# A change to a kernel

A Trainium2 kernel in Tile. Each change is traced through the code before it is run; then its result is given, and at the end why.

## The inputs

From the reference program:

~~~python
D_MODEL = 1024
BATCH = 1
SEQ = 512
DEPTH = 2
GRID_W = 64
CTX_LEN = 256
N_MIXERS = 2
N_CONV_LAYERS = (DEPTH + N_MIXERS - 1) // N_MIXERS
N_ATTN_LAYERS = DEPTH // N_MIXERS
HEAD_DIM = 128
N_HEADS = D_MODEL // HEAD_DIM
N_KV_HEADS = N_HEADS // 4
GQA_GROUP = N_HEADS // N_KV_HEADS
QKV_DIM = (N_HEADS + 2 * N_KV_HEADS) * HEAD_DIM
ROPE_THETA = 10000.0
ROPE_FREQS = HEAD_DIM // 4
Q_BLOCK = 128
D_FF = 2816
CONV_WIDTH = 3
N_SUBLAYERS = 3
N_MOD = 3
NORM_EPS = 1e-6
MACARON_WEIGHT = 0.5
kernel_name = "hybrid_conv_gqa_macaron_dit"
_drawn_inputs = setup_inputs
def setup_inputs(seed: int = 0) -> dict:
    key = jax.random.key(seed)
    ks = jax.random.split(key, 20)
    d, f = D_MODEL, D_FF
    nrm = jax.random.normal
    return {
        "x": nrm(ks[0], (BATCH, SEQ, d), jnp.float32),
        "c": nrm(ks[1], (BATCH, d), jnp.float32),
        "ctx": nrm(ks[2], (BATCH, CTX_LEN, d), jnp.float32),
        "c_ctx": nrm(ks[3], (d,), jnp.float32),
        "ada_w": nrm(ks[4], (DEPTH, d, N_SUBLAYERS * N_MOD * d), jnp.float32) * (0.5 * d ** -0.5),
        "ada_b": nrm(ks[5], (DEPTH, N_SUBLAYERS * N_MOD * d), jnp.float32) * 0.02,
        "norm_g": 1.0 + 0.02 * nrm(ks[6], (DEPTH, N_SUBLAYERS, d), jnp.float32),
        "final_g": 1.0 + 0.02 * nrm(ks[7], (d,), jnp.float32),
        "ffn_w_in": nrm(ks[8], (DEPTH, 2, d, 2 * f), jnp.float32) * d ** -0.5,
        "ffn_w_out": nrm(ks[9], (DEPTH, 2, f, d), jnp.float32) * f ** -0.5,
        "conv_w_in": nrm(ks[10], (N_CONV_LAYERS, d, 3 * d), jnp.float32) * d ** -0.5,
        "conv_w": nrm(ks[11], (N_CONV_LAYERS, CONV_WIDTH, d), jnp.float32) * CONV_WIDTH ** -0.5,
        "conv_w_out": nrm(ks[12], (N_CONV_LAYERS, d, d), jnp.float32) * d ** -0.5,
        "attn_w_qkv": nrm(ks[13], (N_ATTN_LAYERS, d, QKV_DIM), jnp.float32) * d ** -0.5,
        "attn_q_g": 1.0 + 0.02 * nrm(ks[14], (N_ATTN_LAYERS, HEAD_DIM), jnp.float32),
        "attn_k_g": 1.0 + 0.02 * nrm(ks[15], (N_ATTN_LAYERS, HEAD_DIM), jnp.float32),
        "attn_w_o": nrm(ks[16], (N_ATTN_LAYERS, N_HEADS * HEAD_DIM, d), jnp.float32) * (N_HEADS * HEAD_DIM) ** -0.5,
    }
def setup_inputs(seed=0):
    import zlib
    import numpy as np
    out = dict(_drawn_inputs(seed))
    spreads = {}
    factors = {'ctx': 5.278, 'norm_g': 4.064, 'final_g': 2.861, 'attn_q_g': 8.0, 'attn_k_g': 8.0}
    for name, (base, spread) in spreads.items():
        noise = np.random.default_rng([zlib.crc32(name.encode()), seed]).standard_normal(out[name].shape)
        drawn = base * np.exp(spread * noise) if base else spread * noise
        out[name] = __import__('jax').numpy.asarray(drawn.astype(out[name].dtype))
    for name, factor in factors.items():
        out[name] = (out[name] * factor).astype(out[name].dtype)
    return out
~~~

## The kernel

This version passes the check below. Parts that the changes do not touch are left out, as marked.

~~~python
import numpy as np
from contextlib import ExitStack, contextmanager
import concourse.bass as bass
import concourse.tile as tile
from concourse import mybir
from concourse._compat import with_exitstack
from concourse.masks import make_identity
F32 = mybir.dt.float32
F32R = mybir.dt.float32r
BF16 = mybir.dt.bfloat16
AF = mybir.ActivationFunctionType
ALU = mybir.AluOpType
AX = mybir.AxisListType
PSUM = bass.MemoryType.PSUM
P = 128
D = 1024
KC = D // P
F = 2816
FC = F // P
NL = 512
NX = 256
NT = NL + NX
NH = NT // 2
# ... lines 24 to 30 left out
FFN_PARTS = (2, 4, 4, 4, 4, 4)
LAST_PARTS = (3, 3, 4, 4, 4, 4)
FFN_DIRECT, CONV_DIRECT, BOOT_DIRECT, LAST_DIRECT = 2, 3, 3, 3
# ... lines 34 to 40 left out
BOTH = ((0, NL), (NL, NX))
HALVES = ((0, NL // 2), (NL // 2, NL // 2))
LAST = ((0, 384), (384, 128))
TOKENS = ((0, NH), (NH, NH))
# ... lines 45 to 51 left out
PRODUCTS = {"M1": ("A11", "B11", "A"), "M2": ("A12", "B21", "B"), "M3": ("S4", "B22", "C"), "M4": ("A22", "T4", "A"),
            "M5": ("S1", "T1", "C"), "M6": ("S2", "T2", "A"), "M7": ("S3", "T3", "A")}
T_SLOTS = {"B11": (0, 1), "B21": (2, 3), "B12": (4, 5), "T4": (4, 5), "T1": (6, 7), "B22": (8, 9), "T2": (10, 11), "T3": (12, 13)}
LAST_T_SLOTS = {**T_SLOTS, "T1": (12, 13), "T3": (6, 7)}
F_SLOTS = {(0, 0): 12, (1, 0): 13, (0, 1): 10, (1, 1): 11}
LAST_F_SLOTS = {**F_SLOTS, (0, 0): 6, (1, 0): 7}
# ... lines 58 to 60 left out
WARM = (26, 3, 6)
# ... lines 62 to 66 left out
def segments(off, n):
    out = []
    if off < NL:
        out.append((LAT, off, min(off + n, NL) - off))
    if off + n > NL:
        out.append((CTX, max(off, NL), off + n - max(off, NL)))
    return out
def product_order(count, parts, direct, boot=False):
    ends = {}
    at = 0
# ... lines 77 to 80 left out
    def done(c):
        if c in ends:
            order.append((ends[c], "out"))
# ... lines 84 to 93 left out
    for c in range(direct + 1, count):
        order += [(c, "M1"), (c, "M2"), (c - 1, "M7"), (c, "M5"), (c, "M6"), (c - 1, "M4")]
        if c == count - 1:
            order.append((c, "M7"))
        order.append((c - 1, "M3"))
        done(c - 1)
    order += [(count - 1, "M4"), (count - 1, "M3")]
    done(count - 1)
    return order
@with_exitstack
def backbone(ctx: ExitStack, tc: tile.TileContext, a: dict, out: bass.AP):
# ... lines 105 to 107 left out
    xp = ctx.enter_context(tc.tile_pool(name="xp", bufs=1))
    tmp = ctx.enter_context(tc.tile_pool(name="tmp", bufs=4))
    wp = ctx.enter_context(tc.tile_pool(name="wp", bufs=3))
# ... lines 111 to 121 left out
    def ptile(name, shape=(P, 512)):
        pool, tag = bank[name]
        return pool.tile(list(shape), F32, name=f"ps_{name}", tag=tag)
    packed = ctile("packed", [P, sum(n for _, n in VECTORS)])
    nc.sync.dma_start(packed, a["vectors"])
    vec, at = {}, 0
# ... lines 128 to 148 left out
    def slot(n, shape, name, dt=F32R):
        return xp.tile([P, *shape], dt, name=name, tag=f"T{n}")
# ... lines 151 to 156 left out
    def raw_add(src, shape, users):
        raws.append((src, shape, users))
# ... lines 159 to 163 left out
            t = wp.tile([P, D], F32, name=f"raw{n}", tag="raw", bufs=RAWS)[:, : u * k * P]
# ... lines 165 to 169 left out
    def raw_used(n):
        raw_tiles[n][1] -= 1
        if not raw_tiles[n][1]:
            raw_tiles.pop(n)
# ... lines 174 to 194 left out
    def w_fill(most=1 << 30):
        end = state["next"] + most
        while state["next"] < min(len(stream), end):
# ... lines 198 to 209 left out
            ready.append((where, dst))
# ... lines 211 to 215 left out
    def w_get(most=1 << 30):
# ... lines 217 to 220 left out
        taken.append(where)
# ... lines 222 to 230 left out
    def add_plain(raw, u, ks, where=None, event=None):
# ... lines 232 to 234 left out
        stream.append((event, where, ks.stop - ks.start, make))
# ... lines 236 to 241 left out
    def add_out(w, k0, npart, held=None, key="", events=(None, None), extra=None, event=None):
# ... lines 243 to 251 left out
    def add_products(key, sources, order, parts, direct, out_w, held, home=None):
        raw = {}
# ... lines 254 to 261 left out
        for c, m in order:
            if m == "first":
                for q in range(4):
                    for cc in range(direct):
                        stream.append((None, home(cc, q), 4, None))
# ... lines 267 to 282 left out
    def add_product(g, u, m):
# ... lines 284 to 308 left out
        stream.append((None, None, 4, make))
    ffn_order = {boot: product_order(FC, FFN_PARTS, BOOT_DIRECT if boot else FFN_DIRECT, boot) for boot in (False, True)}
    last_order = product_order(FC, LAST_PARTS, LAST_DIRECT)
# ... lines 312 to 315 left out
    def starts(parts):
        out = [0]
        for n in parts:
            out.append(out[-1] + n)
        return out
    def o_place(g, m):
        if g == 0:
            return None, "late" if m >= 4 else None
        if m < 4:
            return ("home", ("o", m)), "late"
# ... lines 326 to 328 left out
    def w_list():
        f0 = starts(LAST_PARTS)
# ... lines 331 to 337 left out
        ffn_products(0, 0, lambda c, q: ("home", ("late", 3 * q + c)) if 3 * q + c >= GRANULES else None)
# ... lines 339 to 354 left out
        add_products("f12", sources, last_order, LAST_PARTS, LAST_DIRECT, lambda p: (a["ffn_w_out"][3], f0[p], LAST_PARTS[p]), LAST_HELD)
# ... lines 356 to 360 left out
    def ada_setup(bp):
# ... lines 362 to 368 left out
        boot_tiles["sums"] = bp.tile([P, 4, 2], F32, name="ads", tag="ads")
# ... lines 370 to 376 left out
    def ada_direct(n, loaded):
        ps = ptile("B")
# ... lines 379 to 386 left out
        pt = ptile("S" if n == 4 else "B", (P, 4, P))
        for j in range(4):
            pe.transpose(pt[:, j, :], row[:, j * P : (j + 1) * P], boot_tiles["ident"])
        yield
        sums = boot_tiles["sums"]
        dve.tensor_reduce(out=sums, in_=pt.rearrange("p j (g c) -> p j c g", g=4)[:, :, :2, :], axis=AX.X, op=ALU.add)
        if n < 4:
            ks = slice(2 * n, 2 * n + 2)
            dve.tensor_tensor(out=mods[0][:, 0:2, ks, :], in0=sums.rearrange("p (m k) v -> p m k v", m=2), in1=ada_b[:, 0, 0:2, ks].unsqueeze(3).to_broadcast((P, 2, 2, 2)), op=ALU.add)
            dve.scalar_tensor_tensor(out=scl[:, ks, :], in0=mods[0][:, 1, ks, :], scalar=1.0, in1=norm_g[:, 0, 0, ks].unsqueeze(2).to_broadcast((P, 2, 2)), op0=ALU.add, op1=ALU.mult)
            if n == 3:
                ada_done.update((0, hm) for hm in range(4))
        else:
            ks = slice(4 * (n - 4), 4 * (n - 4) + 4)
            dve.tensor_tensor(out=mods[0][:, 2, ks, :], in0=sums, in1=ada_b[:, 0, 2, ks].unsqueeze(2).to_broadcast((P, 4, 2)), op=ALU.add)
# ... lines 402 to 404 left out
    def ada_next(n):
        if n < ahead["limit"]:
            i, m, k, c0 = ada_blocks[n]
            pool, tag = (tmp, "r") if ahead["key"] == "c01" else (ahead["pool"], "aw")
            w = ada_loaded[n] = pool.tile([P, HALF], F32, name=f"aw{i}_{m}_{k}_{c0}", tag=tag, bufs=ADA_DEPTH[ahead["key"]])
            nc.sync.dma_start(w, a["ada_t"][i, m, k, :, c0 : c0 + HALF])
    def ada_block(n, v, nv):
        while n not in ada_loaded:
            ada_next(ada_freed.pop(0))
# ... lines 414 to 419 left out
        if v == nv - 1:
            ada_loaded.pop(n)
            ada_freed.append(n + ADA_DEPTH[ahead["key"]])
            if k == KC - 1 and c0:
                ada_done.update({(i, 2 * m), (i, 2 * m + 1)})
# ... lines 425 to 433 left out
    def ada_list():
        vectors = [(i, m) for i in range(2) for m in range(9) if i or m > 2]
        t0 = 0
        for key, t1 in ADA_BY.items():
            first = len(ada_blocks)
            tasks = ada_tasks[key] = []
            for c0 in (0, HALF):
                if c0:
                    tasks += [lambda: rows_load(HALF)] + [rest] * 8 + [rows_silu] + [rest] * 3
                for i, m in vectors[t0:t1]:
                    nv = mod_groups(i, m)
                    for k in range(KC):
                        tasks += [lambda n=len(ada_blocks), v=v, nv=nv: ada_block(n, v, nv) for v in range(nv)]
                        ada_blocks.append((i, m, k, c0))
            ada_range[key] = first, len(ada_blocks)
            t0 = t1
    def bg_start(key, pool, slots):
        tasks = ada_tasks.pop(key, [])
        pace.update(tasks=tasks, steps=len(tasks), done=0, now=0, slots=slots, total=sum(slots.values()))
        if tasks:
            ahead.update(pool=pool, key=key, start=ada_range[key][0], limit=ada_range[key][1])
    def bg(at):
        while ada_freed:
            ada_next(ada_freed.pop(0))
# ... lines 458 to 466 left out
        pace["now"] += pace["slots"].get(at, 0)
        due = min(pace["steps"], -(-pace["steps"] * pace["now"] // pace["total"]))
# ... lines 469 to 492 left out
    def preload_ln_exp():
        tc.keep_in_program_order(act.preload_act_table_set(LN_EXP))
    def rsqrt(r, ps, rows, n, dim):
        y = tmp.tile([P, NL], F32, name="y", tag="t")[:rows, :n]
        act.activation(y, ps, AF.Ln, scale=1.0 / dim)
# ... lines 498 to 507 left out
    def rstd_of(th, tl, n, dim, r):
        ps = ptile("S")[:, :n]
        pe.matmul(ps, ones_r, th, start=True, stop=False)
        pe.matmul(ps, ones_r, tl, start=False, stop=True)
# ... lines 512 to 544 left out
    H_SLOTS = {"full": ((0, 1, 2, 3), (4, 5, 8, 9), 2, NT), "lat": ((0, 1, 2), (3, 6, 7), 3, NL)}
    def norm_steps(i, s, grp, rs, layout):
        off, n = grp
        his, los, per, width = H_SLOTS[layout]
        late = []
        def low():
            m, t = late.pop()
            shifted_low(hl[m][:, off : off + n], hh[m][:, off : off + n], i, s, grp, m, t)
        def step(m):
            if off == 0 and m % per == 0:
                h2 = slot(his[m // per], [per, width], f"h{m}")
                l2 = slot(los[m // per], [per, width], f"hl{m}")
                for q in range(min(per, KC - m)):
                    hh[m + q], hl[m + q] = h2[:, q, :], l2[:, q, :]
            t = scaled(grp, rs[0], m)
            shifted(hh[m][:, off : off + n], i, s, grp, m, t)
            if late:
                low()
            late.append((m, t))
            if m == KC - 1:
                low()
        return [lambda m=m: step(m) for m in range(KC)]
    lay = dict(n=NH, tokens=TOKENS, groups=BOTH, total=NT, T=T_SLOTS, F=F_SLOTS)
    T, full = {}, {}
    region = []
    def in_order():
        region.append(ExitStack())
        region[0].enter_context(tc.manual_schedule(engines=BOOT_ORDERED))
    def free_order():
        region.pop().close()
    def t_tiles(name):
        T[name] = [slot(n, [4, lay["n"]], f"t{name}{z}") for n, z in zip(lay["T"][name], "hl")]
    def t_split(name, src, ks):
        split(T[name][0][:, ks], T[name][1][:, ks], src[:, ks])
# ... lines 579 to 585 left out
    def opening(i, s):
        one, two = lay["tokens"]
# ... lines 588 to 590 left out
        def normed(half, tok, p):
            if p == 0:
                full[half, tok] = slot(lay["F"][half, tok], [4, lay["n"]], f"f{half}{tok}", F32)
            off, n = lay["tokens"][tok]
            m = 4 * half + PAIRS[p].start
            dve.tensor_tensor(out=full[half, tok][:, PAIRS[p]], in0=xs(slice(m, m + 2), off, n), in1=rs[lay["tokens"][tok]].unsqueeze(1).to_broadcast((P, 2, n)), op=ALU.mult)
        def modulated(half, tok, p, mode=None):
            off, n = lay["tokens"][tok]
            for k in range(PAIRS[p].start, PAIRS[p].stop):
                m = 4 * half + k
                for v, o, w in segments(off, n):
                    at = full[half, tok][:, k, o - off : o - off + w]
# ... lines 603 to 607 left out
        def parted(half, tok, p, which="both"):
# ... lines 609 to 611 left out
            hi, lo = T[name][0][:, PAIRS[p]], T[name][1][:, PAIRS[p]]
            src = full[half, tok][:, PAIRS[p]]
# ... lines 614 to 617 left out
        def entered(m, which):
            half, k = divmod(m, 4)
            at = full[half, 0][:, k]
            if k == 0 and which == "hi":
                t_tiles(f"B{half + 1}1")
            hi, lo = (t[:, k] for t in T[f"B{half + 1}1"])
# ... lines 624 to 628 left out
                act.activation(at, at, AF.Identity, scale=scale, bias=shift)
                act.activation(hi, at, AF.Copy)
            else:
                dve.tensor_tensor(out=lo, in0=at, in1=hi.bitcast(F32), op=ALU.subtract)
        def minus(o, x, y, p):
            dve.tensor_tensor(out=o[:, PAIRS[p]], in0=x[:, PAIRS[p]], in1=y[:, PAIRS[p]], op=ALU.subtract)
        def sums(which, p):
            if which == "T1":
                minus(full[0, 0], full[0, 1], full[0, 0], p)
            elif which == "T2":
# ... lines 639 to 649 stand in the diff
                t_tiles(which)
            t_split(which, full[which] if which in full else full[0, 0], PAIRS[p])
        def squares(tok, ms):
            for m in ms:
                sq_add(m, lay["tokens"][tok])
        def parts(tok):
            rs["parts", tok] = norm_parts(lay["tokens"][tok])
        def root(tok):
            rstd(lay["tokens"][tok], rs["parts", tok])
        def start():
            full.clear()
# ... lines 661 to 663 left out
        return dict(evict=evict, start=start, squares=squares, parts=parts, root=root, normed=normed, entered=entered, modulated=modulated, parted=parted, sums=sums, sum_parted=sum_parted)
    def mm3(ps, wh, wl, xh, xl, first, last, **kw):
        pe.matmul(ps, wh, xh, start=first, stop=False, **kw)
        pe.matmul(ps, wh, xl, start=False, stop=False, **kw)
        pe.matmul(ps, wl, xh, start=False, stop=last, **kw)
    def banks(grp, count, own=False):
        off, n = grp
        got = []
        tag = "A" if off == 0 else "B"
        if n > 256 or own:
            return [ptile(tag) for _ in range(count)]
        for c in range(0, count, 2):
            t = ptile(tag, (P, 2, 256))
# ... lines 677 to 686 stand in the diff
        off, n = grp
        up = list(zip(units, ps))
        order = [(k, q) for k in range(KC) for q in up] if interleave else [(k, q) for q in up for k in range(KC)]
        for q, (k, (unit, p)) in enumerate(order):
            hook = hooks.get(q, mid if 2 * q == len(order) else None)
            if hook:
                hook()
            wh, wl = unit[k // 4]
            mm3(p[:, :n], wh[:, k % 4, :], wl[:, k % 4, :], hh[k][:, off : off + n], hl[k][:, off : off + n], k == 0, k == KC - 1)
    def w_units(count):
        return [[w_get(), w_get()] for _ in range(count)]
    pending = []
    gates = []
    def settle():
        while pending:
            pending.pop(0)()
# ... lines 703 to 709 stand in the diff
                mm3(ps[u][:, :n], wh[:, f, :], wl[:, f, :], gh[f][:, off : off + n], gl[f][:, off : off + n], f == 0, f == npart - 1)
            if gates:
                gates.pop()()
            for m, p in zip(ms, ps):
                for v, o, w in segments(off, n):
                    x = xs(m, o, w)
                    dve.scalar_tensor_tensor(out=x, in0=p[:, o - off : o - off + w], scalar=gat[:, m, v : v + 1], in1=x, op0=ALU.mult, op1=ALU.add)
        held = []
        major = width == 3
        for m0 in range(0, KC, width):
            ms = range(m0, min(m0 + width, KC))
            units = [w_get() for _ in ms]
            if after:
                run(passes[0], ms, units, major)
                held.append((ms, units))
                for m in ms:
                    sq_add(m, passes[0])
                if m0 < KC // 2 <= m0 + width:
                    preload_ln_exp()
# ... lines 729 to 731 left out
            else:
                for grp in groups:
                    run(grp, ms, units, major)
                    major = False
                    yield
                w_done()
            major = False
        if after:
            in_order()
            steps = iter(after(passes[0], norm_parts(passes[0])))
# ... lines 742 to 744 left out
            for j in range(0, KC, n2):
                ms, units = zip(*flat[j : j + n2])
                run(passes[1], ms, units, False)
                for what, n in behind.get(j, ()):
                    if what == "norm":
                        for _ in range(n):
                            for step in [next(steps, None)]:
                                if step:
                                    step()
# ... lines 754 to 756 left out
            for step in steps:
                step()
            w_done()
            held_tiles.clear()
            pending.extend(after(passes[1], norm_parts(passes[1])))
# ... lines 762 to 765 left out
    def out_close(gh, gl, npart, op):
        one, two = lay["tokens"]
        def run(grp, ms, units, major=False):
            off, n = grp
            ps = out_banks(grp, len(ms))
            todo = [(f, u) for f in range(npart) for u in range(len(ms))] if major else [(f, u) for u in range(len(ms)) for f in range(npart)]
            for f, u in todo:
                wh, wl = units[u]
                mm3(ps[u][:, :n], wh[:, f, :], wl[:, f, :], gh[f][:, off : off + n], gl[f][:, off : off + n], f == 0, f == npart - 1)
            for m, p in zip(ms, ps):
                for v, o, w in segments(off, n):
                    x = xs(m, o, w)
                    dve.scalar_tensor_tensor(out=x, in0=p[:, o - off : o - off + w], scalar=gat[:, m, v : v + 1], in1=x, op0=ALU.mult, op1=ALU.add)
        in_order()
        held = []
        for m0 in range(0, KC, 3):
            ms = range(m0, min(m0 + 3, KC))
            units = [w_get(2) for _ in ms]
            run(one, ms, units, m0 == 0)
            held += zip(ms, units)
            op["squares"](0, ms)
            if m0 == 3:
                preload_ln_exp()
# ... lines 789 to 795 left out
        for m, unit in held:
            run(two, [m], [unit])
            for name, *args in behind.get(m, ()):
# ... lines 799 to 801 left out
    def attention_close(old, new, units, op):
        one, two = lay["tokens"]
# ... lines 804 to 810 left out
        for m in range(KC):
            fresh.append(w_get(0))
            add_heads(one, m, [(fresh[m], new)], out_banks(one, 1)[0])
# ... lines 814 to 818 left out
        for m in range(KC):
            unit, where = units[m]
            add_heads(two, m, [(unit, old), (fresh[m], new)], out_banks(two, 1)[0])
            taken.extend(where)
            w_done()
            for name, *args in behind.get(m, ()):
# ... lines 825 to 827 left out
    def add_heads(grp, m, sources, ps):
        off, n = grp
        todo = [(*unit, oh[f], ol[f], f) for unit, (oh, ol) in sources for f in range(4)]
        for q, (wh, wl, xh, xl, f) in enumerate(todo):
            mm3(ps[:, :n], wh[:, f, :], wl[:, f, :], xh[:, off : off + n], xl[:, off : off + n], q == 0, q == len(todo) - 1)
        if gates:
            gates.pop()()
        x = xs(m, off, n)
        dve.scalar_tensor_tensor(out=x, in0=ps[:, :n], scalar=gat[:, m, 0:1], in1=x, op0=ALU.mult, op1=ALU.add)
    OPENING = {(0, 0): [("squares", 1, [7])], (0, 2): [("parts", 1)], (2, 0): [("root", 1)],
               (2, 1): [("normed", 0, 1, 0), ("modulated", 0, 1, 0, "short"), ("parted", 0, 1, 0, "hi"), ("normed", 0, 1, 1)],
               (2, 2): [("modulated", 0, 1, 1, "short"), ("parted", 0, 1, 0, "lo"), ("parted", 0, 1, 1, "hi"), ("normed", 1, 1, 0)],
               (2, 3): [("modulated", 1, 1, 0, "short"), ("parted", 0, 1, 1, "lo"), ("parted", 1, 1, 0, "hi"), ("normed", 1, 1, 1)],
               (3, 0): [("modulated", 1, 1, 1, "short"), ("parted", 1, 1, 0, "lo"), ("parted", 1, 1, 1, "hi")],
# ... lines 842 to 848 stand in the diff
                    op[name](*args)
            return go
# ... lines 851 to 858 stand in the diff
        return hooks
    def out_phase(*args):
        for _ in out_steps(*args):
            pass
    def gated(gp, count, width, per, tags):
        got = []
        for z in "hl":
            chunks = []
            for f in range(0, count, per):
                t = gp.tile([P, per, width], F32R, name=f"g{z}{f}", tag=tags(z, f // per))
                chunks += [t[:, q, :] for q in range(per)]
            got.append(chunks)
        return got
    behind_outs = []
    def products(gp, key, order, parts, direct, chunk, straight, out_args, after, passes, hooks, hold):
        live = {}
        boot = hooks.get("boot")
        at = starts(parts)
        total = at[-1]
        pairs = [0]
        begin, end = 10 if key == "c01" else 12, 7 * (total - 2 - direct) - 1
        slots, count = {}, 0
        for c, m in order:
            if m == "out":
                if begin <= count <= end:
                    slots.update({(count, 1 + q): OUT_WEIGHT[q % 2] for q in range(6)})
            elif c >= direct:
                count += 1
                if begin <= count <= end:
                    slots[count, 0] = 1
        bg_start(key, stage["aw"], slots)
        traced_products = 0
        def first_half():
            grains = [[] for _ in range(direct)]
            for q in range(4):
                for c in range(direct):
                    grains[c].append(w_get(0))
            mark = taken[:]
            taken.clear()
            banks_of = [[ptile(t, (P, NH)) for t in "AC"] for _ in range(direct)]
# ... lines 899 to 904 left out
            def run_k(m, c):
                kh, k = divmod(m, 4)
                xh, xl = T[f"B{kh + 1}1"]
# ... lines 908 to 914 left out
            for c in range(direct):
                evictions.append(lambda c=c: straight(c, 0, banks_of[c]))
        def directly(n, c, m):
# ... lines 918 to 921 left out
            if kh not in st["taken"]:
                mark = len(taken)
                st[kh] = [w_get(0) for _ in range(2)]
                st["taken"][kh] = taken[mark:]
                del taken[mark:]
            if kh == 0:
                st["ps", half] = [ptile(t, (P, lay["n"])) for t in ("BS" if pairs[0] == (0 if boot else 3) else "AC")]
                pairs[0] += 1
            xh, xl = T[f"B{kh + 1}{half + 1}"]
            for k in range(4):
                for (wh, wl), ps in zip(st[kh], st["ps", half]):
                    mm3(ps, wh[:, k, :], wl[:, k, :], xh[:, k, :], xl[:, k, :], kh == 0 and k == 0, kh == 1 and k == 3)
                if (n, k) in hooks:
                    hooks[n, k]()
                if k == 2 and half:
                    w_fill(1)
            st["used"][kh] = st["used"].get(kh, 0) + 1
# ... lines 939 to 941 left out
            if kh == 1:
                evictions.append(lambda ps=st["ps", half]: straight(c, half, ps))
                if n not in hold:
                    evict()
        def product(c, m):
            st = live.setdefault(c, {})
            _, tname, tag = PRODUCTS[m]
            first = m in ("M1", "M2", "M5")
            if first:
                st[tag] = ptile(tag, (P, lay["n"]))
            ps = st[tag]
            wh, wl = w_get()
            th, tl = T[tname]
# ... lines 955 to 957 left out
            if c == total - 1:
                traced.add((key, m))
            if m == "M1":
                st["g1"] = qp.tile([P, lay["n"]], F32, name="g1", tag="g1", bufs=2)
# ... lines 962 to 964 left out
            elif m == "M5":
                st["c22"] = qp.tile([P, lay["n"]], F32, name="c22", tag="c22", bufs=2)
                act.activation(st["c22"], ps, AF.Copy)
            elif m == "M6":
                st["g2"] = qp.tile([P, lay["n"]], F32, name="g2", tag="g2", bufs=2)
# ... lines 970 to 976 left out
            else:
                dve.tensor_tensor(out=st["g2"], in0=ps, in1=st["g2"], op=ALU.add)
                chunk(c, "c12", st)
                live.pop(c)
        steps = [n for n, (c, m) in enumerate(order) if m != "out" and c < direct]
        for n, (c, m) in enumerate(order):
            if m == "out":
                last = c == len(parts) - 1
                if last and after == "final":
                    out_last(*out_args(c), gp)
                elif last and isinstance(after, dict):
                    out_close(*out_args(c), after)
                else:
                    steps_of = out_steps(lay["groups"], passes, *out_args(c), after if last else None, out_banks, 3)
                    for q, _ in enumerate(steps_of):
                        bg((traced_products, 1 + q))
                    if n in hooks:
                        hooks[n]()
# ... lines 995 to 1003 left out
            if n in hooks and m != "out":
                hooks[n]()
            if n == steps[-1]:
                free_order()
    def ffn(gp, i, s, after, passes, hooks, parts=FFN_PARTS, order=ffn_order[False], direct=FFN_DIRECT, hold=(1, 3)):
        st_g = {}
        at = starts(parts)
        part = {f: p for p in range(len(parts)) for f in range(at[p], at[p + 1])}
        key = f"f{i}{s}"
        def g_of(f):
            p = part[f]
            if p not in st_g:
                st_g[p] = gated(gp, parts[p], lay["total"], 2, lambda z, q: f"G{'hl'.index(z) * 2 + q}")
            return [x[f - at[p]] for x in st_g[p]]
        def chunk(f, what, st):
            if what == "c11":
                act.activation(st["g1"], st["g1"], AF.Silu)
            elif what == "c21":
# ... lines 1022 to 1024 left out
                split(gh[:, : lay["n"]], gl[:, : lay["n"]], g1)
            elif what == "c12":
# ... lines 1027 to 1032 left out
                split(gh[:, lay["n"] :], gl[:, lay["n"] :], g2)
        def straight(f, half, ps):
            if f == half == 0:
                gates.append(lambda: gate_vec(i, s, True))
            off, n = lay["tokens"][half]
            t = qp.tile([P, lay["n"]], F32, name="gd", tag="c22" if f == 2 else f"g{1 + half}", bufs=2)
# ... lines 1039 to 1049 left out
            else:
                behind_outs.append(lambda: list(parts_of_g()))
        def out_args(p):
            gh, gl = st_g.pop(p)
            return gh, gl, parts[p]
        products(gp, key, order, parts, direct, chunk, straight, out_args, after, passes, hooks, hold)
    def conv(gp, i, s, after, passes, hooks):
        st_z, us = {}, {}
        def z_of(j):
            p = j // 4
            if p not in st_z:
                st_z[p] = gated(gp, 4, NT, 2, lambda z, q: f"G{'hl'.index(z) * 2 + q}")
# ... lines 1062 to 1101 left out
        def straight(c, half, ps):
# ... lines 1103 to 1111 left out
            else:
                if half == 0:
                    gates.append(lambda: gate_vec(i, s, False))
                for j in range(2):
                    gate_out(j, half, ps[j])
        def out_args(p):
            zh, zl = st_z.pop(p)
            return zh, zl, 4
        with tc.tile_pool(name="conv", bufs=1) as cp:
            products(gp, "c01", conv_order, (6, 6), CONV_DIRECT, chunk, straight, out_args, after, passes, hooks, (1, 3))
    def attention(gp, i, s, after):
        isq = HD ** -0.5
        kh, kl = ([gp.tile([P, NT], F32R, name=f"k{z}{g}", tag=f"k{z}{g}") for g in range(KVH)] for z in "hl")
        vh, vl = ([gp.tile([P, 6, HD], F32R, name=f"v{z}{g}", tag=f"v{z}{g}") for g in range(KVH)] for z in "hl")
        rq = gp.tile([P, 4, HEADS], F32, name="rq", tag="rq")
        nrq = gp.tile([P, 4, HEADS], F32, name="nrq", tag="nrq")
        qf = []
        ident = gp.tile([P, P], F32, name="ident", tag="ident")
        make_identity(nc, ident)
        for u in range(2):
            homes["o", u] = lambda n, u=u: gp.tile([P, 2, D // 2], F32R, name=n, tag=f"wo{u}")
        for u, tags in ((2, ("kh0", "kl0")), (3, ("vh0", "vl0")), (4, ("th", "tl"))):
            homes["o", u] = lambda n, tags=tags: [gp.tile([P, D // 2], F32R, name=f"{n}{t}", tag=t) for t in tags]
        part_tiles[:] = (gp, "th"), (gp, "tl")
        with psum(B=2, S=1, Q=1), ExitStack() as core:
# ... lines 1137 to 1141 left out
            pq = ptile("Q")
# ... lines 1143 to 1166 left out
            def q_head(p, h):
                if h % 2 == 0:
                    pair = gp.tile([P, 2, NL], F32, name=f"qs{h}", tag=f"wo{h // 2 % 2}")
# ... lines 1170 to 1177 left out
                        pe.matmul(pq[32 * g : 32 * g + 32, :], pick[:, 1 - row : 33 - row], squares[4 * row + g], start=(row == 0), stop=(row == 1), tile_position=(0, 32 * g), skip_group_check=True)
                return post
            lat, cxt = BOTH
            heads = []
            def behind(n):
                work = {}
                def step(j):
                    if j:
                        work["post"]()
                    if j < n:
# ... lines 1188 to 1194 stand in the diff
                if not qf:
                    for q in range(0, HEADS, 3):
                        t = slot((6, 7, 10)[q // 3], [3, NL], f"qf{q}", F32)
                        qf.extend(t[:, c, :] for c in range(min(3, HEADS - q)))
                project(lat, unit, [p], hooks=behind(n))
                w_done()
                heads.append(lambda: q_head(p, h))
            def k_project(grp, n):
                ps = banks(grp, 2, own=(grp is lat))
                project(grp, wk, ps, interleave=(grp is lat), hooks=behind(n))
# ... lines 1205 to 1220 left out
            wv = [w_get() for _ in range(4)]
            def value_chunk(sc, count=0):
                post = heads.pop(0)() if count else None
                p = ptile("B", (P, 2, 256))[:, 0, :]
                ts = slice(sc * P, (sc + 1) * P)
                for k in range(KC):
                    if post and k == KC // 2:
                        post()
                        post = heads.pop(0)() if count > 1 else None
# ... lines 1230 to 1242 left out
            sums = tmp.tile([P, NL], F32, name="r8", tag="r", bufs=2)
            act.activation(sums, pq, AF.Copy)
            value_chunk(2)
            pt = ptile("S", (P, 4, P))
            for b in range(4):
                pe.transpose(pt[:, b, :], sums[:, b * P : (b + 1) * P], ident)
            each = tmp.tile([P, 4, HEADS], F32, name="each", tag="each", bufs=1)
            dve.tensor_scalar_add(each.rearrange("p b (c g) -> p b c g", g=4), pt.rearrange("p b (g c) -> p b c g", g=4)[:, :, :2, :], EPS * HD)
# ... lines 1251 to 1255 left out
            def o_tiles(g):
                got = []
                for n in ((4, 5, 8), (11, 12, 13))[g]:
                    t = slot(n, [3, NL], f"o{n}")
                    got += [t[:, c, :] for c in range(3)]
                return got[:4], got[4:8]
            early.close()
            bank["T"], bank["O"] = bank["B"], bank["Q"]
            cp = core.enter_context(tc.tile_pool(name="core", bufs=2))
            core.enter_context(psum(C=2))
            gates.append(lambda: gate_vec(i, s, False))
            st = {"turns": 0}
            def scores(h, blk):
                g = h // 4
                if blk == 0:
                    qh = tmp.tile([P, NL], F32R, name="qh", tag="r", bufs=2)
                    ql = gp.tile([P, NL], F32R, name="ql", tag=("th", "tl")[h % 2])
# ... lines 1273 to 1276 left out
                sc = ptile("C", (P, 1024))[:, :NT]
# ... lines 1278 to 1286 left out
                act.activation(pr, sc, AF.Exp, bias=sm[:, 1:2], scale=rq[:, blk, h : h + 1], accum_out=sm[:, 2:3])
                dve.reciprocal(sm[:, 3:4], sm[:, 2:3])
                if blk % 2:
                    act.activation(pr, pr, AF.Copy, scale=sm[:, 3:4])
                else:
                    dve.tensor_scalar_mul(pr, pr, sm[:, 3:4])
                return pr
            def turn(h, blk, pr):
                half, qq = divmod(blk, 2)
                if qq == 0:
                    st["p"] = [slot(2 * half + z, [6, 2 * P], f"p{z}") for z in range(2)]
# ... lines 1298 to 1304 stand in the diff
                    split(ph[:, *at], pl[:, *at], pt)
                return ph, pl
            def values(h, half, ph, pl):
                g = h // 4
                if half == 0:
                    st["po"] = ptile("O", (P, 2, 2 * P))
                    if h % 4 == 0:
                        st["o", g] = o_tiles(g)
                p = st["po"][:, half, :]
                oh, ol = st["o", g]
                for c in range(6):
# ... lines 1316 to 1321 left out
            def add_first(m):
                mark = len(taken)
                unit = w_get(0)
                units.append((unit, taken[mark:]))
                del taken[mark:]
                add_heads(HALVES[0], m, [(unit, st["o", 0])], ptile("A"))
# ... lines 1328 to 1330 left out
            ready.append(scores(*blocks[1]))
# ... lines 1332 to 1334 left out
            for n, (h, blk) in enumerate(blocks):
                if n + 2 < len(blocks):
                    ready.append(scores(*blocks[n + 2]))
                if n == 4:
                    traced.add("late")
                if n == 27:
                    traced.add("turned")
                if n == 16:
                    bank["A"] = bank["S"]
                if n in FILLS:
                    w_fill(1)
                p = turn(h, blk, ready[n])
                ready[n] = None
                next(work, None)
                if blk % 2:
                    work = values(h, blk // 2, *p)
                    if n > 16:
                        add_first((n - 17) // 2)
            for _ in work:
# ... lines 1354 to 1360 stand in the diff
        one, two = LAST
        held, roots = [], {}
        ones = gp.tile([P, P], F32, name="ones", tag="ones")
        eps = gp.tile([P, two[1]], F32, name="epsw", tag="epsw")
        dve.memset(ones, 1.0)
        dve.memset(eps, EPS * D / P)
        def run(grp, ms, units):
            off, n = grp
            if n > 256:
                ps = out_banks(grp, len(ms))
            else:
                pair = out_banks(grp, 1)[0].rearrange("p (u n) -> p u n", u=2)
                ps = [pair[:, u] for u in range(len(ms))]
            for (wh, wl), p in zip(units, ps):
                for f in range(npart):
                    mm3(p[:, :n], wh[:, f, :], wl[:, f, :], gh[f][:, off : off + n], gl[f][:, off : off + n], f == 0, f == npart - 1)
            for m, p in zip(ms, ps):
                x = xs(m, off, n)
                dve.scalar_tensor_tensor(out=x, in0=p[:, :n], scalar=gat[:, m, 0:1], in1=x, op0=ALU.mult, op1=ALU.add)
# ... lines 1380 to 1383 left out
        def scaled(grp, m, count, queue):
            off, n = grp
            x = x_all[:, m : m + count, off : off + n]
            dve.tensor_tensor(out=x, in0=x, in1=roots[grp].unsqueeze(1).to_broadcast((P, count, n)), op=ALU.mult)
            queue.dma_start(out[m : m + count, :, off : off + n].rearrange("m p n -> p m n"), x)
        for m0 in range(0, KC, 2):
            ms = range(m0, m0 + 2)
            units = [w_get() for _ in ms]
            held.append((ms, units))
            run(one, ms, units)
# ... lines 1394 to 1396 left out
            if m0 == 2:
                preload_ln_exp()
        in_order()
        parts = norm_parts(one)
        sums = ptile("S")[:, : two[1]]
        squares = {}
        def add_squares(ms):
            for m in ms:
                pe.matmul(sums, ones, squares[m], start=(m == 0), stop=False)
        for ms, units in held:
            run(two, ms, units)
            if ms[0] == 2:
                root = ptile("A")[:, : one[1]]
# ... lines 1410 to 1415 left out
            for m in ms:
                squares[m] = gp.tile([P, two[1]], F32, name="sq", tag="sq", bufs=4)
# ... lines 1418 to 1422 left out
        pe.matmul(sums, ones, eps, start=False, stop=True)
# ... lines 1424 to 1427 left out
        rsqrt(roots[two], sums, P, two[1], D)
# ... lines 1429 to 1433 left out
    def then(i, s, layout):
        def go(grp, parts):
# ... lines 1436 to 1440 left out
            return [lambda: rs.append(norm_rstd(grp, *parts))] + norm_steps(i, s, grp, rs, layout)
        return go
    with tc.tile_pool(name="apool", bufs=1) as apool, tc.tile_pool(name="g0", bufs=1) as gp, tc.tile_pool(name="qp", bufs=1) as qp, psum(A=3, B=1, C=3, S=1):
# ... lines 1444 to 1448 left out
        def run(steps, n=1):
            for _ in range(n):
                next(steps, None)
        @contextmanager
        def aw_pool():
            with tc.tile_pool(name="aw", bufs=1) as stage["aw"]:
                yield
        with tc.tile_pool(name="boot", bufs=1) as bp:
# ... lines 1457 to 1459 left out
            for n, make in ((8, lambda n: gp.tile([P, 2, D // 2], F32R, name=n, tag="G1")), (9, lambda n: gp.tile([P, 2, D // 2], F32R, name=n, tag="G3")),
                            (10, lambda n: slot(6, [2, D // 2], n)), (11, lambda n: slot(7, [2, D // 2], n))):
                homes["late", n] = make
            def three(n):
                return slot(n, [3, NL], f"ada{n}", F32)
            def three_g(q):
                return gp.tile([P, 3, NL], F32, name=f"adg{q}", tag=f"G{q}")
            def by_raws(n):
                return [(wp.tile([P, 2, NL], F32, name=f"adraw{n}", tag="raw", bufs=RAWS), k, k + 2) for k in range(0, KC, 2)]
# ... lines 1469 to 1471 left out
            pieces = []
            def piece(tiles):
                n = len(pieces)
                pieces.append(ada_direct(n, ada_load(n, tiles)))
# ... lines 1476 to 1493 left out
            for n in range(4 * BOOT_DIRECT):
                _, where, k, _ = stream[n]
                units.append(place(n, where, k))
                ready.append((where, units[n]))
                state["next"] += 1
                state["open"] += where is None
            def warm(n):
                idle = ptile("A", (P, 3, P))
                for _ in range(n):
                    pe.matmul(idle, ones_r, ones_r.unsqueeze(1).to_broadcast((P, 3, P)), start=True, stop=True)
            def parts_of_w(q, c):
# ... lines 1505 to 1518 stand in the diff
            run(pieces[0], 2)
            warm(WARM[2])
            def first_steps(run_k):
                def enter(m):
                    return [("entered", m, "hi"), ("entered", m, "lo")]
                behind = {0: [("w", 0, 0), *enter(0), ("w", 0, 1)], 1: [("w", 0, 2), *enter(1)], 2: [("normed", 0, 0, 1), ("w", 1, 0)], 3: [("vector", 1, 3), ("w", 1, 1)], 4: [("vector", 1, 1), ("w", 1, 2)],
                          5: [("vector", 1, 1), *enter(2)], 6: [("squares", 1, range(2))], 7: [*enter(3), ("normed", 1, 0, 0)], 8: [("w", 2, 0)],
                          9: [("vector", 2, 3), ("squares", 1, range(2, 4))], 10: [("vector", 2, 1), ("w", 2, 1)], 11: [("vector", 2, 1), *enter(4), ("squares", 1, range(4, 6))], 12: [("w", 2, 2), ("squares", 1, range(6, 8))],
                          13: [*enter(5), ("parts", 1)], 14: [("normed", 1, 0, 1)],
                          15: [("root", 1), ("vector", 3, 3), ("w", 3, 0)], 16: [("vector", 3, 1), ("w", 3, 1)], 17: [("vector", 3, 1), *enter(6)],
# ... lines 1529 to 1532 left out
                for n in range(KC * BOOT_DIRECT):
                    do(*behind.get(n, ()))()
                    run_k(*divmod(n, BOOT_DIRECT))
            def do(*items):
                def go():
                    for name, *args in items:
                        own[name](*args) if name in own else op[name](*args)
                return go
            own = {"vector": lambda n, m: run(pieces[n], m), "w": parts_of_w}
            hooks = {"boot": first_steps, (1, 1): do(("evict",)), (1, 3): do(("sums", "T1", 0)), (2, 0): do(("sums", "T1", 1)),
                     (3, 2): do(("vector", 5, 1)), (3, 3): do(("vector", 5, 2)), (4, 1): do(("vector", 5, 2)), (5, 1): do(("sums", "T3", 0), ("sums", "T3", 1)),
                     6: do(("sum_parted", "T1", 0), ("sum_parted", "T1", 1), ("sums", "T2", 0), ("sums", "T2", 1)),
                     7: do(("sum_parted", "T2", 0), ("sum_parted", "T2", 1)),
                     9: do(("sums", "T4", 0), ("sums", "T4", 1), ("sum_parted", "T3", 0), ("sum_parted", "T3", 1), ("sum_parted", "T4", 0), ("sum_parted", "T4", 1))}
            op1 = opening(0, 1)
            with aw_pool():
                ffn(gp, 0, 0, op1, TOKENS, hooks, order=ffn_order[True], direct=BOOT_DIRECT, hold=(0,))
        op2 = opening(0, 2)
        with aw_pool():
            conv(gp, 0, 1, op2, TOKENS, opening_hooks(op1, 12))
        op3 = opening(1, 0)
        with aw_pool():
            ffn(gp, 0, 2, op3, TOKENS, opening_hooks(op2, 8))
        with aw_pool():
            ffn(gp, 1, 0, then(1, 1, "full"), BOTH, opening_hooks(op3, 8))
        assert not ada_tasks
    with tc.tile_pool(name="sums", bufs=1) as sp, ExitStack() as stage["banks"]:
        stage["ssq"] = lambda: sp.tile([P, NT], F32, name="ssq", tag="ssq")
        op4 = opening(1, 2)
# ... lines 1562 to 1568 stand in the diff
    col = (t % GRID_W).astype(np.float32)
    inv = (np.float32(ROPE_THETA) ** (-np.arange(NF, dtype=np.float32) / np.float32(NF))).astype(np.float32)
    c = np.empty((P, NL), np.float32)
    s = np.empty((P, NL), np.float32)
    for ax, pos in enumerate((row, col)):
        ang = inv[:, None] * pos[None, :]
        for half in range(2):
            sl = slice(64 * half + 32 * ax, 64 * half + 32 * ax + 32)
            c[sl] = np.cos(ang)
            s[sl] = np.sin(ang) if half else -np.sin(ang)
    return c, s
def _layout(i):
# ... lines 1581 to 1585 left out
    xt = np.concatenate([arr("x")[0], arr("ctx")[0]], axis=0).T
    o["x"] = xt.reshape(KC, P, NT)
    o["cvec"] = np.stack([vec(arr("c")[0]).T, vec(arr("c_ctx")).T], axis=-1)
# ... lines 1589 to 1596 left out
    o["final_g"] = vec(arr("final_g")).T
# ... lines 1598 to 1613 left out
    o["vectors"] = np.concatenate([o.pop(n).reshape(P, -1) for n, _ in VECTORS], axis=1)
    return {k: np.ascontiguousarray(v, dtype=np.float32) for k, v in o.items()}
def kernel(**inputs):
# ... lines 1617 to 1628 left out
    got = r.results[0]["out_0"]
    return np.ascontiguousarray(got.reshape(D, NL).T)[None]
~~~

## The check

Each version is built for the chip and then run in the instruction-level simulator with its race detector on. The run must end, and the outputs must be finite and agree with the reference within bounds. A version can fail by a data race, a semaphore race, a deadlock, NaN or inf, wrong values, a read of memory that it has not written, or a refusal by the build. The simulator fills memory that was never written with NaN and refuses most reads of bytes that still belong to an earlier tile. Tile gives a tile its slot at its first write; tiles of one tag take their slots in the order in which the code first writes them, while other ready work may be reordered; a deadlock over slots is found when the kernel is built. The race detector takes semaphore waits and drains, with what follows from them, as order. Queue order serves between TensorE's matmuls and transposes, except in the row-tile case below; on another engine it does not order a compute instruction's write after an earlier compute instruction's read, whatever the distance. It also counts as data races, when nothing orders them, two engines on one PSUM bank and 32-partition quadrant, reads included; two matmuls from different row tiles of one tiling mode into one bank and quadrant; and two Pool instructions in which different Q7 cores both read or both write the same 16 partitions, the cores being counted from each operand's start partition. A wait on an engine's compute instruction covers its earlier compute instructions. Most reads of SBUF or PSUM bytes last written under another tensor's name are refused, padding included.

## Change 1, to the kernel above

~~~diff
--- before.py
+++ after.py
@@ -639,11 +639,11 @@
                 minus(full[0, 0], full[1, 1], full[0, 0], p)
             elif which == "T3":
                 if p == 0:
-                    full["T3"] = gp.tile([P, 4, lay["n"]], F32, name="fT3", tag="G1")
+                    full["T3"] = gp.tile([P, 4, lay["n"]], F32, name="fT3", tag=lay.get("T3", "G1"))
                 minus(full["T3"], full[1, 1], full[0, 1], p)
             else:
                 if p == 0:
-                    full["T4"] = gp.tile([P, 4, lay["n"]], F32, name="fT4", tag="G3")
+                    full["T4"] = gp.tile([P, 4, lay["n"]], F32, name="fT4", tag=lay.get("T4", "G3"))
                 minus(full["T4"], full[1, 0], full[0, 0], p)
         def sum_parted(which, p):
             if p == 0:
@@ -677,10 +677,10 @@
             got += [t[:, 0, :], t[:, 1, :]][: count - c]
         return got
     out_turn = [0]
-    def out_banks(grp, count):
+    def out_banks(grp, count, opens=False):
         got = []
-        for _ in range(count):
-            got.append(ptile("CA"[out_turn[0] % 2]))
+        for n in range(count):
+            got.append(ptile("CAA"[n] if opens else "CA"[out_turn[0] % 2]))
             out_turn[0] += 1
         return got
     def project(grp, units, ps, interleave=False, mid=None, hooks={}):
@@ -703,7 +703,7 @@
     def out_steps(groups, passes, gh, gl, npart, after, alloc, width):
         def run(grp, ms, units, major):
             off, n = grp
-            ps = alloc(grp, len(ms))
+            ps = alloc(grp, len(ms), major and not after)
             todo = [(f, u) for f in range(npart) for u in range(len(ms))] if major else [(f, u) for u in range(len(ms)) for f in range(npart)]
             for f, u in todo:
                 wh, wl = units[u]
@@ -842,7 +842,7 @@
                (3, 1): [("parted", 1, 1, 1, "lo")], (4, 1): [("evict",)], (4, 2): [("sums", "T1", 0)], (4, 3): [("sums", "T1", 1)], (5, 0): [("sum_parted", "T1", 0)],
                (5, 1): [("sum_parted", "T1", 1)], (5, 3): [("sums", "T2", 0)], (6, 0): [("sums", "T2", 1)], (6, 2): [("sums", "T3", 0), ("sums", "T3", 1)]}
     LAST_MOVED = {(2, 0): (1, 0), (2, 1): (1, 1), (2, 2): (1, 2), (2, 3): (1, 3), (3, 0): (2, 0), (3, 1): (2, 1)}
-    def opening_hooks(op, count, moved={}):
+    def opening_hooks(op, count, moved={}, late=False):
         def do(items):
             def go():
                 for name, *args in items:
@@ -851,8 +851,15 @@
         hooks = {moved.get(at, at): do(items) for at, items in OPENING.items()}
         if count > 8:
             hooks[7, 0], hooks[7, 2] = do([("sum_parted", "T2", 0)]), do([("sum_parted", "T2", 1)])
-            hooks[8, 0] = do([("sums", "T4", 0), ("sums", "T4", 1), ("sum_parted", "T3", 0), ("sum_parted", "T3", 1)])
-            hooks[9, 1] = do([("sum_parted", "T4", 0), ("sum_parted", "T4", 1)])
+            if late:
+                hooks.pop((6, 2))
+                hooks[6, 1], hooks[6, 3] = do([("sums", "T3", 0)]), do([("sums", "T3", 1)])
+                hooks[8, 1], hooks[9, 1] = do([("sums", "T4", 0)]), do([("sums", "T4", 1)])
+                hooks[10, 1], hooks[11, 1] = do([("sum_parted", "T3", 0)]), do([("sum_parted", "T3", 1)])
+                hooks[12] = do([("sum_parted", "T4", 0), ("sum_parted", "T4", 1)])
+            else:
+                hooks[8, 0] = do([("sums", "T4", 0), ("sums", "T4", 1), ("sum_parted", "T3", 0), ("sum_parted", "T3", 1)])
+                hooks[9, 1] = do([("sum_parted", "T4", 0), ("sum_parted", "T4", 1)])
         else:
             hooks[8] = do([("sum_parted", "T2", 0), ("sum_parted", "T2", 1)])
             hooks[10] = do([("sums", "T4", 0), ("sums", "T4", 1), ("sum_parted", "T3", 0), ("sum_parted", "T3", 1), ("sum_parted", "T4", 0), ("sum_parted", "T4", 1)])
@@ -1188,7 +1195,7 @@
                         work["post"] = heads.pop(0)()
                 if n:
                     step(0)
-                return {3 * j + 2 * (n == 1): lambda j=j: step(j) for j in range(1, n + 1)}
+                return {3 * j + 4 * (n == 1): lambda j=j: step(j) for j in range(1, n + 1)}
             def q_project(h, n, tag="A"):
                 p = ptile(tag)
                 unit = w_units(1)
@@ -1298,7 +1305,7 @@
                 ph, pl = st["p"]
                 for c0 in (0, 3):
                     st["turns"] += 1
-                    pt = ptile("T" if h >= 4 or st["turns"] % 3 else "S", (P, 4, P))[:, :3, :]
+                    pt = ptile("T" if h >= 4 or st["turns"] % 3 != 2 else "S", (P, 4, P))[:, :3, :]
                     for c in range(3):
                         pe.transpose(pt[:, c, :], pr[:, (c0 + c) * P : (c0 + c + 1) * P], ident)
                     at = slice(c0, c0 + 3), slice(qq * P, (qq + 1) * P)
@@ -1354,7 +1361,7 @@
                 pass
             traced.add("heads")
         part_tiles[:] = (tmp, "t"), (tmp, "t")
-        lay.update(n=NL // 2, tokens=HALVES, groups=((0, NL),), total=NL, T=LAST_T_SLOTS, F=LAST_F_SLOTS)
+        lay.update(n=NL // 2, tokens=HALVES, groups=((0, NL),), total=NL, T=LAST_T_SLOTS, F=LAST_F_SLOTS, T3="fT3", T4="fT4")
         stage["banks"].enter_context(psum(A=3, B=1, C=3, S=1))
         attention_close(st["o", 0], st["o", 1], units, after)
     def out_last(gh, gl, npart, gp):
@@ -1505,14 +1512,12 @@
                 hi, lo = units[BOOT_DIRECT * q + c]
                 split(hi, lo, pairs[q][:, 2 * c : 2 * c + 2, :].rearrange("p u (k c) -> p (u k) c", c=P))
             warm(WARM[0])
+            preload_ln_exp()
             op["squares"](0, range(KC))
-            preload_ln_exp()
             op["parts"](0)
             op["root"](0)
             warm(WARM[1])
-            run(pieces[0], 1)
-            warm(WARM[1])
-            run(pieces[0], 1)
+            run(pieces[0], 2)
             warm(WARM[1])
             run(pieces[0], 1)
             op["normed"](0, 0, 0)
@@ -1562,7 +1567,7 @@
         with tc.tile_pool(name="g1", bufs=1) as gp:
             attention(gp, 1, 1, op4)
         with tc.tile_pool(name="g2", bufs=1) as gp, tc.tile_pool(name="q2", bufs=1) as qp, tc.tile_pool(name="aw2", bufs=1) as stage["aw"]:
-            ffn(gp, 1, 2, "final", None, opening_hooks(op4, 12, LAST_MOVED), LAST_PARTS, last_order, LAST_DIRECT)
+            ffn(gp, 1, 2, "final", None, opening_hooks(op4, 12, LAST_MOVED, True), LAST_PARTS, last_order, LAST_DIRECT)
 def _rope_tables():
     t = np.arange(NL)
     row = (t // GRID_W).astype(np.float32)
~~~

### Trace

1. The diff, in order.
 - `sums`: T3/T4 scratch tags become `lay.get("T3", "G1")` and `lay.get("T4", "G3")`.
 - `out_banks`: an `opens` argument picks PSUM tags C, A, A. `out_steps` passes `major and not after`.
 - `opening_hooks`: a `late` flag moves T3/T4 sums and splits to (6,1), (6,3), (8,1), (9,1), (10,1), (11,1) and 12.
 - `behind`: the single hook key goes from 5 to 7.
 - `turn`: the S bank is taken at turns 2, 5, 8 instead of 3, 6, 9.
 - `lay.update`: adds tags fT3 and fT4.
 - Boot: `preload_ln_exp` goes before `squares`, and one `warm(WARM[1])` is dropped.
 - The final `ffn` call passes `late=True`.

2. T3/T4 tags. Until `attention_close`, `lay` has no key "T3", so earlier layers keep G1 and G3. For the last ffn, `gp` inside `opening` is the variable of `backbone`, rebound to pool g2 when the hooks run. Each tile is [128, 4, 256] F32, 4096 bytes per partition, so g2 grows by 8 KiB. Each is written by `minus(full["T3"], ...)` or its T4 twin, pair by pair, before `sum_parted` reads the same pair.

3. Does that space fit? The total needs left-out lines. A partial comparison is possible. In the earlier ffn the four G tags hold 2*768*4 = 6 KiB each, 24 KiB, and g1/g2/c22 with two buffers hold 9 KiB. In the last ffn G is 2*512*4 = 4 KiB each, 16 KiB; with the new 8 KiB that is 24 KiB. The q2 tiles are 6 KiB; ones, epsw and four sq tiles add 0.5+0.5+2 = 3 KiB, and ssq adds 3 KiB. That is 36 KiB against 33 KiB plus apool and aw. No printed line shows an overflow, though the homes of held weights are unseen.

4. Late hooks: do the data dependences hold? T1 overwrites `full[0,0]` at (4,2),(4,3) and is split at (5,0),(5,1). T2 overwrites it at (5,3),(6,0). T3 = full[1,1] - full[0,1], now at (6,1) and (6,3). T2's split, at (7,0),(7,2), writes slots 10 and 11, where `LAST_F_SLOTS` holds full[0,1] and full[1,1]. T3's last read, (6,3), comes before (7,0), so those tiles are dead by then. T4 = full[1,0] - full[0,0] at (8,1),(9,1) needs T2's value, finished at (6,0).

5. T3's split writes slots 6 and 7, where the last layout keeps full[0,0] and full[1,0]. Could (10,1) take them too early? Their last readers are T4's sums at (8,1) and (9,1), plus T2's split at (7,2). All three are traced before (10,1). Splitting T4's sum at (8,1) does not allocate T3, so nothing refuses the second pair at (9,1).

6. T4's split takes slots 4 and 5, B12's. It ran inside step 9 at k = 1 and now runs after entry 12, which is after any B12 read the earlier placement preceded or followed. Its source fT4 has its own tag, so the gated G3 tiles being written meanwhile need not wait for it. With the old tag, gating tiles would want G1 and G3 while the scratch was still unread; the tag hunk removes that.

7. Do keys (10,1) and (11,1) fire? Tuple hooks run only in `directly` at `if (n, k) in hooks`. LAST_DIRECT is 3, and each chunk has two halves and two kh values: 12 steps, matching `count` 12 and, for direct 2, the value 8 with integer hooks 8 and 10. That gives n = 0..11, then entry 12 as a product. The order-building lines are left out; printed counts agree with this. `hooks[12]` runs through `if n in hooks and m != "out"`.

8. Are T3 and T4 ready for their users? In the printed loop `(c - 1, "M7")` reads T3 and `(c - 1, "M4")` reads T4, with c starting at direct+1 = 4. Both come after M1, M2 of chunk 4, and at least one product of chunk 3 precedes. Entry 12 comes before either. `free_order` at n = 11 leaves T4's split in free scheduling, where data dependences still order it.

9. `hooks.pop((6, 2))`: the key exists in OPENING, and LAST_MOVED maps only keys beginning 2 or 3, so there is no KeyError. Keys (6,1),(6,3) collide with none.

10. `out_banks` opening. Only the first width-3 group with `after` empty gets opens, so n is 0, 1, 2 and "CAA"[n] is in range. Tag A has 3 buffers. At an "out" in the printed loop, chunk c-1 is closed, while chunk c holds one A (opened at M1, closed at M4) and one C (M5 to M3). Two A and two C remain; CAA needs two and one. The old turn could give ACA, with the same A demand. Each tile is drained by the `scalar_tensor_tensor` that follows in `run`, so the next M1 obtains a slot. Separate tiles sit in separate banks, so interleaved `start` flags over u clear only their own bank, the zero region the Trainium skill's PSUM page describes. `attention` does not use the argument in printed lines.

11. `behind`: for n == 1 the key is 3 + 4 = 7. With one unit `order` has 8 entries, q = 0..7, so q = 7 exists and `step(1)` runs `work["post"]` before the last k. With two units there are 16. For n = 2 the keys 3 and 6 are unchanged. No post is lost.

12. `turn`: turns 1..6 give T, S, T, T, S, T. T maps to B's two buffers, S has one. The first S use now comes at turn 2; the last S user before it is the `sums` transposes read by `each`, and Tile's release wait covers that. From h >= 4 only T is used, before `bank["A"] = bank["S"]` at n == 16 matters, assuming four blocks per head as the h and FILLS indices imply. The last S use is in head 3, drained by its `split`.

13. Boot. The table preload now precedes the squares. If they run on ScalarE, does the LN_EXP set hold the function? `out_close` already issues `preload_ln_exp()` at m0 == 3 and squares again at m0 == 6, and the ScalarE page lists cheap functions as filler in every set. Piece 0 is advanced 2, 1 and later 2 times, as before (1+1+1+2). Its B tiles ps and pt still follow one another through `row`; the removed `warm` wrote only an idle A tile nobody reads.

14. Weighing: no fault follows from the printed lines. The riskiest new access is T3's split into slots 6 and 7, closed by `hooks[8, 1], hooks[9, 1]` finishing the T4 sums before `hooks[10, 1]`. Remaining doubt is the unseen order lines and the extra 8 KiB in g2. The forecast is a pass.

Verdict before the run: it passes the check (chance of passing: 83 in 100).

### Result

The version passed the check. It also gave the right result on a Trainium2 chip.

## Why change 1 passed

A near version deadlocked:

~~~text
DeadlockException: Deadlock detected!
Tile raw259_20625 (needed by I-20626, InstDMACopy from kernel.py::167) is waiting for a slot of tag 'raw' of pool 'wp' (bufs=5); all of that tag's slots are held by raw254_19930, raw255_20157, raw256_20198, raw257_20301, raw258_20332.
Tile tT2h_20604 (needed by I-20606, InstActivation from kernel.py::152) is waiting for a slot of tag 'T10' of pool 'xp' (bufs=1); all of that tag's slots are held by f01_20399.
If the tiles on a line above must be live at the same time, raise bufs= for their tag or give some of them another tag.
  line 1630, in kernel: with _tile.TileContext(nc) as tc, tc.manual_schedule(engines=ORDERED):
~~~

From that version to this one:

~~~diff
--- before.py
+++ after.py
@@ -854,7 +854,8 @@
             if late:
                 hooks.pop((6, 2))
-                hooks[8, 1], hooks[9, 1], hooks[10, 1], hooks[11, 1] = (do([item]) for item in (("sums", "T3", 0), ("sums", "T3", 1), ("sum_parted", "T3", 0), ("sum_parted", "T3", 1)))
-                hooks[12] = do([("sums", "T4", 0), ("sums", "T4", 1)])
-                hooks[13] = do([("sum_parted", "T4", 0), ("sum_parted", "T4", 1)])
+                hooks[6, 1], hooks[6, 3] = do([("sums", "T3", 0)]), do([("sums", "T3", 1)])
+                hooks[8, 1], hooks[9, 1] = do([("sums", "T4", 0)]), do([("sums", "T4", 1)])
+                hooks[10, 1], hooks[11, 1] = do([("sum_parted", "T3", 0)]), do([("sum_parted", "T3", 1)])
+                hooks[12] = do([("sum_parted", "T4", 0), ("sum_parted", "T4", 1)])
             else:
                 hooks[8, 0] = do([("sums", "T4", 0), ("sums", "T4", 1), ("sum_parted", "T3", 0), ("sum_parted", "T3", 1)])
~~~

The new schedule could most easily break over slots T10 and T11. In the last layout they hold `full[0, 1]` and `full[1, 1]` (`LAST_F_SLOTS`), and then T2's split halves (`"T2": (10, 11)`). T3 is `minus(full["T3"], full[1, 1], full[0, 1], p)`, so both its pairs must be traced before T2's split takes those slots at `hooks[7, 0]`. This version does so with `hooks[6, 1], hooks[6, 3]`.

The near version put T3's two sums at (8,1) and (9,1), after (7,0). Its message says `tT2h_20604` waits for tag `T10`, held by `f01_20399`. T2's split needed the slot, while the holder's remaining readers stood later in the code. In the region that `in_order()` opens (`manual_schedule(engines=BOOT_ORDERED)`) and `free_order()` closes at n = 11, those readers could not go first. The wait on `raw` is likely a knock-on.

The rest of the chain also holds. T4's sums at (8,1) and (9,1) finish with `full[1, 0]` and `full[0, 0]` before T3's split takes slots 6 and 7 at (10,1), under `"T3": (6, 7)`. The tags `fT3` and `fT4` keep both differences apart from the gated G tiles while they wait to be split. The deciding rule comes from the code's slot tables together with the message: with one buffer per tag, a tile's last reader must be traced before the next tile's first write where ordered engines would otherwise keep that reader behind the write or behind work that waits for it.

The trace in hindsight. The forecast was right. Step 4 decided it: it placed T3's last read at (6,3), before T2's split at (7,0), on slots T10 and T11, of which the near version's message names T10. Step 5 closed the similar handover of slots 6 and 7. `free_order` closes only the `BOOT_ORDERED` region, while the message shows `manual_schedule(engines=ORDERED)` around the whole kernel. Recounted: 12 direct steps, the single hook at 7 among entries 0 to 7, S at turns 2, 5 and 8, two new tiles of 4096 bytes, and five advances of piece 0.

Steps 7 and 8 rested partly on left-out order lines, step 3 on an incomplete space total, step 12 on unseen block order, and step 13 on an unseen engine for the squares. The pass settles that g2's extra 8 KiB fits and that the order works; the chip run also gave the right result.

To carry over. When hooks that read a tile in a one-buffer tag are moved later, list for each slot its next tenant's first write, and check that every remaining reader of the old tenant still stands before it in the code order on the ordered engines.
